# A change to a kernel

A Trainium2 kernel in raw Bass. Each change is traced through the code before it is run; then its result is given, and at the end why.

## The inputs

From the reference program:

~~~python
D_MODEL = 1024
BATCH = 1
SEQ = 512
DEPTH = 2
CHUNK = 64
RMS_EPS = 1e-6
DN_WIDTH = D_MODEL // 2
DN_DHEAD = 128
DN_HEADS = DN_WIDTH // DN_DHEAD
DN_CONV = 4
SA_WIDTH = D_MODEL // 4
SA_DHEAD = 64
SA_HEADS = SA_WIDTH // SA_DHEAD
SA_DKV = SA_DHEAD
IDX_HEADS = 4
IDX_DHEAD = 64
IDX_TOPK_MAX = 256
Q_BLOCK = 128
HG_WIDTH = D_MODEL // 4
HG_DHEAD = 64
HG_HEADS = HG_WIDTH // HG_DHEAD
D_MIX = DN_WIDTH + SA_WIDTH + HG_WIDTH
D_FF = 2816
FFN_CONV = 3
SPLIT_SIZES = (DN_WIDTH, DN_WIDTH, DN_WIDTH, DN_WIDTH, DN_HEADS, DN_HEADS,
               SA_WIDTH, SA_DKV, SA_DKV, IDX_HEADS * IDX_DHEAD, IDX_DHEAD, IDX_HEADS,
               HG_WIDTH, HG_WIDTH, HG_WIDTH, HG_WIDTH)
D_IN = sum(SPLIT_SIZES)
SPLIT_POINTS = tuple(int(p) for p in np.cumsum(SPLIT_SIZES)[:-1])
HEAD_DIM = 64
LRU_WIDTH = D_MODEL // 2
LRU_BLOCKS = LRU_WIDTH // HEAD_DIM
SB_HEADS = D_MODEL // 256
FOX_HEADS = D_MODEL // 256
SB_WIDTH = SB_HEADS * HEAD_DIM
CONV_WIDTH = 4
LRU_C = 8.0
def setup_inputs(seed=0):
    out = dict(first_inputs(seed))
    for name, value in second_inputs(seed + 1).items():
        if name != "x":
            out[name + "_2"] = value
    return out
def setup_inputs(seed=0):
    import zlib
    import numpy as np
    out = dict(_drawn_inputs(seed))
    spreads = {}
    factors = {'hg_lb': 7.337,
     'hg_norm': 2.996,
     'b_fgate_2': 34.216,
     'conv_b_2': 2.889,
     'b_rgate_2': 57.214,
     'b_igate_2': 32.888,
     'g_qk_2': 3.513}
    for name, (base, spread) in spreads.items():
        noise = np.random.default_rng([zlib.crc32(name.encode()), seed]).standard_normal(out[name].shape)
        drawn = base * np.exp(spread * noise) if base else spread * noise
        out[name] = __import__('jax').numpy.asarray(drawn.astype(out[name].dtype))
    for name, factor in factors.items():
        out[name] = (out[name] * factor).astype(out[name].dtype)
    return out
~~~

## The kernel

This version passes the check below. Parts that the changes do not touch are left out, as marked.

~~~python
import math
from contextlib import ExitStack
import concourse.bass as bass
import numpy as np
from concourse import mybir
F32 = mybir.dt.float32
F32R = mybir.dt.float32r
U32 = mybir.dt.uint32
ALU = mybir.AluOpType
AF = mybir.ActivationFunctionType
AX = mybir.AxisListType
P = 128
T = 512
D = 1024
KT = 8
NF = 22
HGROUPS = (6, 6, 5, 5)
# ... lines 18 to 48 left out
    at, out = 0, []
# ... lines 50 to 56 left out
    for g, (at, n) in enumerate(groups):
# ... lines 58 to 61 left out
def slab_plan(parts):
    out = []
    for kind, l, j in parts:
# ... lines 65 to 70 left out
        else:
            up, down, at = ("ffn_w_up", "ffn_w_down", (l,)) if kind == "ffn1" else ("w_ffn_up_2", "w_ffn_down_2", (l, j // 2))
# ... lines 73 to 80 left out
    where, at = {}, 0
# ... lines 82 to 92 left out
for _name, _n in [("ident", P), ("ones", P), ("bones", P), ("cumU", P), ("cumL", P), ("negL", P), ("negU", P),
                  ("mL", P), ("mU", 6 * P), ("negC", P), ("past", P), ("cmask", T), ("one", 1), ("eps", 1),
# ... lines 95 to 98 left out
def constants():
    c = np.zeros((P, NCONST), np.float32)
    def put(name, a):
        at, n = CONSTS[name]
# ... lines 103 to 105 left out
    same = r // 64 == s // 64
    put("ident", r == s)
# ... lines 108 to 114 left out
    put("mL", low[0])
    put("mU", np.concatenate([m.T for m in low], 1))
# ... lines 117 to 123 left out
def pack(inputs, parts):
    a = {k: np.asarray(v) for k, v in inputs.items()}
    plan = slab_plan(parts)
    w = np.zeros((max(len(plan), 1), P, KT, P), np.float32)
    for i, (name, at, k0, kn, runs) in enumerate(plan):
# ... lines 129 to 135 left out
    def put(name, l, v):
        prm[:v.shape[0], where[name, l]:where[name, l] + v.shape[1]] = v
    def cols(v):
        return v.reshape(-1, P).T
    for l in range(LAYERS):
# ... lines 141 to 150 left out
        for name in ("dn_a_log", "dn_dt_bias"):
            put(name, l, np.broadcast_to(a[name][l], (P, 4)))
    put("c_2", 0, cols(a["c_2"][0]))
    gates = np.zeros((LAYERS, P, 8, P), np.float32)
    for l in range(LAYERS):
        for g, name in enumerate(("w_rgate_2", "w_igate_2")):
            for j in range(8):
                s = slice(64 * (j % 2), 64 * (j % 2) + 64)
# ... lines 159 to 167 left out
HALF = (slice(0, T // 2), slice(T // 2, T))
# ... lines 169 to 179 left out
def ready(*tokens):
    return max([t[2] for t in flat(tokens)], default=0.0) + HOP
def width(ap):
    n = 1
    for s in ap.shape[1:]:
        n *= s
    return n
class Queue:
    def __init__(self, sem):
        self.sem, self.count, self.todo, self.met, self.free = sem, 0, [], {}, 0.0
    def add(self, emit, after, us):
        start, waits = self.free, []
        for sem, value, at in flat(after):
            start = max(start, at + HOP)
            if self.met.get(sem.name, 0) < value:
                self.met[sem.name] = value
                waits.append((sem, value))
        self.free = start + us
        self.count += 1
        self.todo.append((waits, emit, self.sem, 1))
        return (self.sem, self.count, self.free)
    def add_dma(self, emit, after, sem, value, us):
        start, waits = self.free, []
        for s, v, at in flat(after):
            start = max(start, at + HOP)
            if self.met.get(s.name, 0) < v:
                self.met[s.name] = v
                waits.append((s, v))
        self.free = start + us
        self.todo.append((waits, emit, sem, 16))
        return (sem, value, self.free + 2.0)
    def add_plain(self, emit, us):
        self.free += us
        self.todo.append(([], emit, None, 0))
# ... lines 214 to 220 left out
class Banks:
# ... lines 222 to 225 left out
    def take(self):
        while not self.idle:
            if self.lender and len(self.lender.idle) > 2:
                return self.lender.idle.pop(0)
            yield None
        return self.idle.pop(0)
    def give(self, bank, *tokens):
        self.home[bank.name].idle.append((bank, list(tokens)))
def program(nc, x, w, prm, cst, gates, ada, out, parts=PARTS):
    where, ncol = column_map()
    plan = slab_plan(parts)
    with ExitStack() as ctx:
        def sb(name, shape, dt=F32, scope=ctx):
            return scope.enter_context(nc.sbuf_tensor(name, shape, dt))
        def sem(name):
            return ctx.enter_context(nc.semaphore(name))
        SP, PE, ACT, DVE, POOL = (Queue(sem(f"s_{n}")) for n in ("sp", "pe", "act", "dve", "pool"))
# ... lines 243 to 247 left out
        hh = sb("hh", [P, KT, T], F32R)
# ... lines 249 to 261 left out
        main, side = Banks(ps[:3]), Banks(ps[3:])
        def C(name, i=0):
            at, n = CONSTS[name]
            return csts[:, at:at + n] if n <= P or name == "cmask" else csts[:, at + i * P:at + (i + 1) * P]
# ... lines 266 to 272 left out
                loaded[0] = sets[0]
        def act(o, i, func, *after, scale=1.0, bias=0.0, accum=None):
            table(func)
            us = 0.09 + width(o) / 1200 + 0.09 * (not isinstance(scale, float)) + 0.09 * (not isinstance(bias, float))
            if accum is None:
                return ACT.add(lambda e: e.activation(o, i, func, bias=bias, scale=scale), after, us)
            return ACT.add(lambda e: e.activation(o, i, func, bias=bias, scale=scale, accum_out=accum), after, us + 0.1)
        def tt(o, a, b, op, *after):
            return DVE.add(lambda e: e.tensor_tensor(o, a, b, op), after, 0.1 + width(o) / 960)
        def stt(o, a, s, b, op0, op1, *after):
            return DVE.add(lambda e: e.scalar_tensor_tensor(o, a, s, b, op0, op1), after, 0.13 + width(o) / 960)
        def ts(o, a, s1, s2, op0, op1, *after):
            if op1 is None:
                return DVE.add(lambda e: e.tensor_scalar(o, a, s1, None, op0), after, 0.13 + width(o) / 1900)
            return DVE.add(lambda e: e.tensor_scalar(o, a, s1, s2, op0, op1), after, 0.13 + width(o) / 1900)
        def vcopy(o, a, *after):
            return DVE.add(lambda e: e.tensor_copy(o, a), after, 0.1 + width(o) / 1200)
        def recip(o, a, *after):
# ... lines 291 to 299 stand in the diff
            us = 0.0
            for o, a, b, _, _ in items:
                n = width(b)
                us += 0.213 * max(n, 256) / 512 if b.dtype == F32R else max(n, a.shape[-1]) / 600
            def emit(e):
                for o, a, b, first, last in items:
                    r = e.matmul(o, a, b, start=first, stop=last)
                return r
            return PE.add(emit, after, us)
        def tr(items, *after):
            def emit(e):
                for o, a, i in items:
                    r = e.transpose(o, a, i)
                return r
            return PE.add(emit, after, 0.11 * len(items))
        def paced(f, n):
            def go(*a, **k):
                yield ready(*a[n:])
# ... lines 318 to 324 stand in the diff
        hfree = [[None, None] for _ in range(KT)]
        hbusy = {}
        have = {}
        live = []
        def need(*keys):
            for k in keys:
                while k not in have:
                    yield None
            return [have[k] for k in keys]
        class Weights:
            loads = splits = uses = 0
            ring = [(whi[i], wlo[i], [[], []]) for i in range(NSPLIT)]
            place = {}
            cut = set()
            held = {}
            landed = {}
            raw_free = {}
            room = []
# ... lines 343 to 359 left out
            def split(self):
# ... lines 361 to 369 left out
                cuts = [slice(0, n // 2), slice(n // 2, n)] if s in self.cut else [slice(0, n)]
                t1 = [act(hi[:, c], r[:, c], AF.Copy, t, free if len(cuts) == 1 else free[i]) for i, c in enumerate(cuts)]
                t2 = [tt(lo[:, c], r[:, c], hi[:, c].bitcast(F32), ALU.subtract, t, a) for c, a in zip(cuts, t1)]
                self.raw_free[s] = t2[-1]
                self.landed[s] = [[t1[0], t1[-1]], t2[-1]]
# ... lines 375 to 395 left out
            def free(self, s, t, early=None):
                hi, lo, _ = self.held.pop(s)
                if s not in self.place:
                    self.ring.append((hi, lo, [early or t, t]))
# ... lines 400 to 407 left out
        def product(bank, slab, rhs_hi, rhs_lo, toks, kts, c, *after):
            _, hi, lo, t_hi, t_lo = slab
            for k in range(kts):
                a = hi[:, k * P:(k + 1) * P]
                mm([(bank[:, c], a, rhs_hi(k)[:, c], k == 0, False), (bank[:, c], a, rhs_lo(k)[:, c], False, False)],
# ... lines 413 to 415 left out
            for k in range(0, kts, 2):
                ks = range(k, min(k + 2, kts))
                t = mm([(bank[:, c], lo[:, i * P:(i + 1) * P], rhs_hi(i)[:, c], False, i == kts - 1) for i in ks], t_lo)
                yield 0.0
            return t
        def project(rhs_hi, rhs_lo, toks, kts):
            bank, free = yield from main.take()
            slab = W.use()
            t = yield from product(bank, slab, rhs_hi, rhs_lo, toks, kts, slice(0, T), free)
# ... lines 425 to 435 left out
        def opening():
            out = []
            for n in range(BEGIN):
# ... lines 439 to 441 left out
                out.append((bank, W.use(), free))
            for h, c in enumerate(HALF):
                for k in range(KT):
                    while htok[k][h] is None:
                        yield None
                    b = slice(k * P, (k + 1) * P)
                    last = k == KT - 1
                    done = []
                    for bank, (_, hi, lo, t_hi, t_lo), free in out:
                        done.append(mm([(bank[:, c], hi[:, b], hh[:, k, c], k == 0, False), (bank[:, c], hi[:, b], hl[:, k, c], False, False),
# ... lines 452 to 461 left out
        def closing(tail, rhs_hi, rhs_lo, toks, kts, evac, then):
            table(AF.Ln)
            main.lender = side
            for n in range(KT - tail):
                bank, t = yield from project(rhs_hi, rhs_lo, toks, kts)
                main.give(bank, evac(n, bank, slice(0, T), None, t))
            slabs = []
            for h, c in enumerate(HALF):
                for n in range(tail):
                    bank, free = yield from main.take()
                    if h == 0:
                        slabs.append(W.use())
# ... lines 474 to 487 left out
                live.append([0.0, then(h)])
# ... lines 489 to 492 left out
        class Stats:
            def __init__(self):
                self.n, self.acc, self.last = [0, 0], [None, None], [None, None]
            def add(self, src, half, *after):
                hs = (0, 1) if half is None else (half,)
                c = slice(0, T) if half is None else HALF[half]
                i = self.n[hs[0]]
                free = [sq_free.get((h, "a" if i == 0 else i % 2)) for h in hs]
                dst = (sqa if i == 0 else sqb[i % 2])[:, c]
                t = act(dst, src, AF.Square, *after, free, scale=1.0 / 32)
                a = t
                if 0 < i < KT - 1:
                    a = ptt(sqa[:, c], dst, sqa[:, c], ALU.add, t, [self.acc[h] for h in hs])
                for h in hs:
                    self.n[h] += 1
                    if i < KT - 1:
                        self.acc[h] = a
                        if i:
                            sq_free[h, i % 2] = a
                    else:
                        self.last[h] = t
                return t
        def rstd(st, h):
# ... lines 516 to 518 left out
            t = mm([(bank[:, c], C("ones"), sqa[:, c], True, False), (bank[:, c], C("ones"), sqb[(KT - 1) % 2][:, c], False, True)],
# ... lines 520 to 523 left out
            return act(rs[:, c], rs[:, c], AF.Exp, t, scale=-0.5)
        def split_hi(i, src, *after, shift=None, half=None):
            c = slice(0, T) if half is None else HALF[half]
            free = hfree[i] if half is None else hfree[i][half]
            if shift is None:
                return act(hh[:, i, c], src, AF.Copy, *after, free)
            return act(hh[:, i, c], src, AF.Identity, *after, free, bias=shift)
        def split_lo(i, src, a, *after, shift=None, half=None):
            c = slice(0, T) if half is None else HALF[half]
# ... lines 533 to 670 left out
        def ffn(kind, l, j, then, beside):
            scope = ExitStack()
            ns = max(HGROUPS) * 2
# ... lines 674 to 704 left out
            def conv(i, tile, bank, t, dst, *after):
                x_ = dx[i]
# ... lines 707 to 816 left out
        def everyone():
            return [(q.sem, q.count, q.free) for q in (PE, ACT, DVE, POOL) if q.count]
        def blocks(ap, n=4):
            return ap.rearrange("p (b c) -> p b c", b=n)
        def spread(ap, n=4):
            return ap.unsqueeze(1).broadcast_to([ap.shape[0], n, ap.shape[1]])
        def B(i):
            return slice(i * P, (i + 1) * P)
        def H(i):
            return slice(64 * i, 64 * i + 64)
        def mixer1(l, then):
# ... lines 828 to 837 left out
            glt = sb(f"glt{l}", [P, 6, 8], F32, scope)
# ... lines 839 to 852 left out
            V, QV, KD, QKT = ([u(6 * h + i) for h in range(4)] for i in range(4))
            WQ = [u(6 * h + 4, 2).rearrange("p a b -> p (a b)") for h in range(4)]
            WORK = [(24, 25, 26, 27), (28, 29, 30, 31), (24, 25, 26, 27), (28, 29, 30, 31)]
# ... lines 856 to 861 left out
            VTOK = NEG[:, 1280:1536].rearrange("p (b d) -> p b d", b=4)
# ... lines 863 to 866 left out
            def conv_in(key, bank, t):
                yield from get(*([conv_free[0]] if conv_free[0] else []))
                b = scaled(XC, bank, slice(0, P), t, evict, *([hv[conv_free[0]]] if conv_free[0] else []))
                main.give(bank, b)
                conv_free[0] = "c" + key
                live.append([ready(b), conv(key, b)])
            def conv(key, b):
# ... lines 874 to 876 left out
                b = yield from xact(dst, XC, AF.Copy, b, arena, scale=w4(3))
                for k in (1, 2, 3):
                    b = yield from xstt(dst[:, k:], XC[:, 0:T - k], w4(3 - k), dst[:, k:], ALU.mult, ALU.add, b)
                hv["c" + key] = b
                if c == 2:
                    qkv = u(6 * h, 3)
                    yield ready(b)
                    hv["qkv", h] = act(qkv, qkv, AF.Silu, *(hv[f"c{x_}{h}"] for x_ in "qkv"))
            def plain(dst, free=arena, func=None, wait=()):
                def go(key, bank, t):
                    yield from get(*wait)
                    a = scaled(dst, bank, slice(0, P), t, free, *(hv[k] for k in wait))
# ... lines 889 to 891 left out
            def ki_in(key, bank, t):
                a = scaled(KI[0:64, :], bank, slice(0, 64), t, arena)
                b = scaled(KI[64:128, :], bank, slice(0, 64), t, arena)
                c = scaled(KB[64:76, :], bank, slice(64, 76), t, arena)
# ... lines 896 to 899 left out
            def kv_in(key, bank, t):
                yield from get("scored", "rows_read")
                a = scaled(KB[0:64, :], bank, slice(0, 64), t, arena)
                b = scaled(KI[64:128, :], bank, slice(64, 128), t, hv["scored"])
                c = scaled(KB[64:128, :], bank, slice(0, 64), t, hv["rows_read"])
                main.give(bank, c)
                hv["k"], hv["v"] = [a, c], b
            evac = {"ki": ki_in, "kv": kv_in}
# ... lines 908 to 918 left out
            def scalars():
# ... lines 920 to 922 left out
                t = tr([(bank[:, b * 12:b * 12 + 12], KB[64:76, B(b)], C("ident")[64:76, 64:76]) for b in range(4)], t, f)
                hv["rows_read"] = t
                t = vcopy(tk[:, :, :], bank[:, 0:48].rearrange("p (b c) -> p b c", b=4), t, arena)
                side.give(bank, t)
                hv["wi"] = ts(wi.rearrange("p (b c) -> p b c", b=4), tk[:, :, 0:4], 1.0 / 16, None, ALU.mult, None, t, arena)
                a = ts(yb[:, :, 0:4], tk[:, :, 4:8], -1.0, None, ALU.mult, None, t, arena)
                b = tt(yb[:, :, 4:8], tk[:, :, 8:12], spread(col("dn_dt_bias", l, 0, 4)), ALU.add, t, arena)
                t = yield from xact(sp[:, :, :], yb[:, :, :], AF.Abs, a, b, arena)
                t = yield from xact(sp[:, :, :], sp[:, :, :], AF.Exp, t, scale=-1.0)
                t = yield from xact(sp[:, :, :], sp[:, :, :], AF.Ln, t, bias=C("one"))
                t = yield from xstt(sp[:, :, :], yb[:, :, :], 0.0, sp[:, :, :], ALU.max, ALU.add, t)
                e = act(ea[:, :], col("dn_a_log", l, 0, 4), AF.Exp, t_in, arena)
                g = yield from xstt(gtok.rearrange("p (b c) -> p b c", b=4), sp[:, :, 4:8], -1.0, spread(ea[:, :]), ALU.mult, ALU.mult, t, e)
                yield ready(g)
                bank, f = yield from side.take()
                p = mm([(bank[:, 0:16], C("cumU"), gtok, True, True), (bank[:, 16:32], C("cumL"), gtok, True, True)], g, f)
                a = ts(gneg, bank[:, 0:16], -1.0, None, ALU.mult, None, p, arena)
                b = tt(gpb.rearrange("p (b c) -> p b c", b=4), bank[:, 0:16].rearrange("p (b c) -> p b c", b=4), sp[:, :, 0:4], ALU.subtract, p, t)
# ... lines 941 to 943 left out
                e = act(beta.rearrange("p (b c) -> p b c", b=4), sp[:, :, 0:4], AF.Exp, t, scale=-1.0)
                hv["tok"] = [g, a, b, c, d, e]
            def scores():
                yield from get("qi0", "qi1", "ki", "wi")
                t0 = DVE.add(lambda e: e.memset(NEG[:, 0:128], 0.0), [arena], 0.2)
                hv["neg", 0] = DVE.add(lambda e: e.memset(NEG[0:64, 64:128], -BIG), [t0], 0.2)
                rl, rfree = [sqa, sqb[0]], [arena, arena]
                tin = [hv["qi0"], hv["qi1"], hv["ki"], hv["wi"]]
                for blk in (3, 2, 1):
                    n = (blk + 1) * P
                    sc = NEG[:, NOFF[blk]:NOFF[blk] + n]
                    for hh in range(4):
                        yield ready(tin)
                        bank, f = yield from side.take()
                        p = mm([(bank[:, 0:n], QI[hh // 2][H(hh % 2), B(blk)], KI[H(hh % 2), 0:n], True, True)], tin, f)
# ... lines 959 to 964 left out
                        else:
                            t = yield from xstt(sc, rl[r][:, 0:n], s, sc, ALU.mult, ALU.add, a, t)
                        rfree[r] = t
                    t = DVE.add(lambda e, s=sc, n=n: e.memset(s[0:64, n - 64:n], BARRED), [t], 0.1)
                    hv["score", blk] = t
                hv["scored"] = [p, rfree]
            def choose(blk):
# ... lines 972 to 975 left out
                for i in range(TOPK // 8):
                    yield ready(t)
                    t = DVE.add(lambda e: e.max(m, sc), [t, arena], us)
                    yield ready(t)
                    t = DVE.add(lambda e: e.match_replace(sc, m, sc, PICKED), [t], us)
                hv["neg", blk] = yield from xts(sc, sc, PICKED, -BIG, ALU.not_equal, ALU.mult, t)
            def dn_head(h):
                v, q, k, Tm = V[h], QV[h], KD[h], QV[h]
                tmp, e1, e2, Um = (u(i) for i in WORK[h])
# ... lines 985 to 991 left out
                for x_, bias in ((k, 0.0), (q, C("lnq"))):
                    t = yield from xact(tmp, x_, AF.Square, tin, t_tmp)
                    yield ready(t)
                    bank, f = yield from side.take()
                    t = mm([(bank[:, :], C("ones"), tmp, True, True)], t, f)
                    t = yield from xact(tmp, bank[:, :], AF.Ln, t, bias=C("eps"))
                    side.give(bank, t)
                    t = yield from xact(tmp, tmp, AF.Exp, t, scale=-0.5, bias=bias)
                    t_tmp = tq = yield from xtt(x_, x_, tmp, ALU.mult, t)
                    if x_ is k:
                        tk_ = t_tmp
                yield ready(tok)
                bank, f = yield from side.take()
                p = mm([(bank[:, B(b)], gtok[:, b * 4 + h:b * 4 + h + 1].broadcast_to([P, P]), C("cumU"), True, True)
                        for b in range(4)], tok, f)
                a = yield from xtt(blocks(e1), spread(C("negL")), blocks(bank[:, :]), ALU.subtract, p, wf)
                b = yield from xtt(blocks(e2), spread(C("negU")), blocks(bank[:, :]), ALU.add, p, wf)
                c = yield from xact(tmp, bank[:, :], AF.Exp, p, a, b, t_tmp)
                side.give(bank, a, b, c)
                for i in range(4):
                    t1 = yield from xact(e1[:, B(i)], e1[:, B(i)], AF.Exp, a, bias=gpb[:, i * 4 + h:i * 4 + h + 1])
# ... lines 1013 to 1019 stand in the diff
                    t2 = yield from xact(e2[:, B(i)], e2[:, B(i)], AF.Exp, b, bias=gneg[:, i * 4 + h:i * 4 + h + 1])
                yield ready(tq, tk_)
                bank, f = yield from side.take()
                p = mm([(bank[:, B(b_)], k[:, B(b_)], q[:, B(b_)], True, True) for b_ in range(4)], tk_, tq, f)
                t_qk = yield from xtt(QKT[h], bank[:, :], e2, ALU.mult, p, t2, arena)
                side.give(bank, t_qk)
                pair = lambda x_, r: x_.rearrange("p (n r c) -> p n r c", r=2, c=64)[:, :, r, :]
# ... lines 1027 to 1035 stand in the diff
                t_U = yield from xact(Um, bank[:, :], AF.Copy, p, wf)
                side.give(bank, t_U)
                hv["dn1", h] = [tk_, d, g, t_qk, tok]
                live.append([0.0, dn_rest(h, tmp, e2)])
# ... lines 1040 to 1054 stand in the diff
                        bank, f = yield from side.take()
                        p = tr([(bank[:, B(b)], Um[:, B(b)], C("ident")) for b in range(4)], t_U, f)
                        t_T = yield from xact(Tm, bank[:, :], AF.Copy, p, y_free)
                        side.give(bank, t_T)
                yield from get(("rest", h))
                t_kd, t_bk, t_bv = hv["rest", h]
                yield ready(t_U, t_bk)
                bank, f = yield from side.take()
                p = mm([(bank[:, B(b)], e2[:, B(b)], Um[:, B(b)], True, True) for b in range(4)], t_U, t_bk, f)
                for r in range(2):
                    t_w = yield from xact(wq[:, :, r, r, :], pair(bank[:, :], r), AF.Copy, p, scale=-1.0)
                side.give(bank, t_w)
                yield ready(t_U, t_bv)
                bank, f = yield from side.take()
                p = mm([(bank[:, B(b)], Um[:, B(b)], bv[:, B(b)], True, True) for b in range(4)], t_U, t_bv, f)
                t_u = yield from xact(V[h], bank[:, :], AF.Copy, p, y_free)
                side.give(bank, t_u)
                hv["work", h] = [p, t_m]
                hv["dn", h] = [d, g, t_qk, t_kd, t_w, t_u]
            def dn_rest(h, tmp, e2):
# ... lines 1075 to 1078 left out
                p = tr([(bank[:, B(b_)], v[:, B(b_)], C("ident")) for b_ in range(4)], tin, f)
                hv["v_read", h] = p
                for i in range(4):
                    t_bv = yield from xact(bv[:, B(i)], bank[:, B(i)], AF.Copy, p, d, g, scale=beta[:, i * 4 + h:i * 4 + h + 1])
# ... lines 1083 to 1085 left out
                p = tr([(bank[:, B(b_)], k[:, B(b_)], C("ident")) for b_ in range(4)], tk_, f)
                for i in range(4):
                    t_kd = yield from xts(KD[h][:, B(i)], bank[:, B(i)], begl[:, i * 4 + h:i * 4 + h + 1], None, ALU.mult, None, p, tok)
                for i in range(4):
                    t_bk = yield from xact(e2[:, B(i)], bank[:, B(i)], AF.Copy, p, t_kd, t_qk, scale=beg[:, i * 4 + h:i * 4 + h + 1])
                side.give(bank, t_kd, t_bk)
                hv["rest", h] = [t_kd, t_bk, t_bv]
            def dn_scan(i):
# ... lines 1094 to 1096 left out
                two = lambda x_: x_.rearrange("p (h v) -> p h v", h=2)
# ... lines 1098 to 1103 left out
                for n in range(8):
                    p_, mine, other, cols = n // 2, H(n % 2), H(1 - n % 2), H(n)
                    if n:
                        yield ready(t_S)
                        bo, f = yield from side.take()
                        p = mm([(bo[:, B(j)], WQ[h][:, B(n)], S[:, j, :], True, True) for j, h in enumerate(hs)], t_S, tin, f)
                        t_u = yield from xtt(uu[mine], two(bo[mine, 0:256]), vv[mine, :, B(p_)], ALU.add, p, u_free[n % 2])
                        a = act(O[other, p_], two(bo[other, 0:256]), AF.Copy, p, t_u, tin)
# ... lines 1112 to 1118 left out
                    if n < 7:
                        p2 = mm([(bk[:, B(j)], KD[h][mine, B(p_)], ur(j), True, True) for j, h in enumerate(hs)], t_u, tin, f)
                    u_free[n % 2] = p = mm([(bk[other, B(2 + j)], QKT[h][mine, cols], ur(j), True, True) for j, h in enumerate(hs)], t_u, tin, f)
                    if n < 7:
                        for j, h in enumerate(hs):
                            if n:
                                t_S = yield from xstt(S[:, j, :], S[:, j, :], glt[:, h, n:n + 1], bk[:, B(j)], ALU.mult, ALU.add, p2, p, t_S)
                            else:
                                t_S = yield from xcopy(S[:, j, :], bk[:, B(j)], p2, p, tin)
                    if n:
                        a = yield from xtt(O[other, p_], two(bk[other, 256:512]), O[other, p_], ALU.add, p, a)
                    else:
                        a = yield from xcopy(O[other, p_], two(bk[other, 256:512]), p, tin)
                    side.give(bk, a, t_S)
                hv["scan", i] = [a, O]
            def dn_out(h):
                (ta, O), = yield from get(("scan", h // 2))
# ... lines 1136 to 1138 left out
                p = tr([(bank[:, B(b)], O[:, b, h % 2, :], C("ident")) for b in range(4)], ta, f)
                sw = lambda x_, r: x_.rearrange("p (n r c) -> p n r c", r=2, c=64)[:, :, r, :]
                for r in range(2):
                    t_o = yield from xact(sw(o, r), sw(bank[:, :], 1 - r), AF.Copy, p)
# ... lines 1143 to 1146 left out
                t = mm([(bank[:, :], C("ones"), tmp, True, True)], t, f)
                t = yield from xact(tmp, bank[:, :], AF.Ln, t, bias=C("eps"), scale=1.0 / P)
                side.give(bank, t)
                t = yield from xact(tmp, tmp, AF.Exp, t, scale=-0.5)
                t = yield from xstt(o, o, col("dn_norm", l), tmp, ALU.mult, ALU.mult, t, t_o)
                yield from get("gates", f"z{h}")
                t = yield from xtt(o, o, z, ALU.mult, t, hv["gates"])
# ... lines 1154 to 1156 left out
            def gates():
                keys = ["z0", "z1", "z2", "z3", "cg0", "cg1"]
                yield from get(*keys)
                for g in (GATE[4], GATE[5], u(38, 2), u(40, 2)):
                    t = yield from xact(g, g, AF.Silu, *(hv[k] for k in keys))
                hv["gates"] = t
            def bounds():
                h0, h1 = col("hg_lb", 0, 0, 2), col("hg_lb", 1, 0, 2)
                lb, rest, lnrest, d = (lbs[:, i, :] for i in range(4))
                t = tt(d, h1, h0, ALU.subtract, t_in, arena)
                a = act(lb, d, AF.Abs, t)
                a = act(lb, lb, AF.Exp, a, scale=-1.0)
                a = act(lb, lb, AF.Ln, a, bias=C("one"))
                b = stt(lnrest, d, 0.0, lb, ALU.max, ALU.add, a)
                b = ts(lnrest, lnrest, -1.0, None, ALU.mult, None, b)
                c = stt(lb, d, 0.0, lb, ALU.min, ALU.subtract, b)
                c = act(lb, lb, AF.Exp, c)
                d = act(rest, lnrest, AF.Exp, b)
                hv["lb"] = [b, c, d]
            def hgrn(j):
                W2 = evict if j else arena
                yield from get("lb", f"cf{j}", f"cq{j}", f"ci{j}")
# ... lines 1179 to 1185 stand in the diff
                if l == 0:
                    t = yield from xstt(KL, f_, 0.0, QL, ALU.min, ALU.subtract, t2, W2)
                    b0 = 0.0
                else:
                    lb, rest, lnrest = (lbs[:, i, j:j + 1] for i in range(3))
                    a = yield from xts(VT, f_, 0.0, None, ALU.min, None, hv[f"cf{j}"], W2)
                    a = yield from xact(VT, VT, AF.Exp, a)
                    b = yield from xts(E, E, lb, lb, ALU.mult, ALU.add, t2, hv["lb"])
                    b = yield from xstt(E, VT, rest, E, ALU.mult, ALU.add, a, b)
                    a = yield from xts(VT, E, 2.0 ** -40, None, ALU.is_lt, None, b)
                    c = yield from xts(KL, VT, 2.0 ** 62 - 1.0, 1.0, ALU.mult, ALU.add, a, W2)
                    b = yield from xtt(E, E, KL, ALU.mult, b, c)
                    b = yield from xact(E, E, AF.Ln, b)
                    b = yield from xstt(E, VT, -62.0 * math.log(2.0), E, ALU.mult, ALU.add, a, b)
                    t = yield from xtt(KL, E, QL, ALU.subtract, b, c, t2)
                    b0 = lnrest
                tB = yield from xscan(Bc, C("cmask"), KL, ALU.mult, ALU.add, t, W2)
                a = yield from xstt(f_, f_, 0.0, QL, ALU.max, ALU.add, t, t2)
                tk_ = yield from xact(f_, f_, AF.Exp, a, hv["lb"], scale=-1.0, bias=b0)
# ... lines 1205 to 1211 stand in the diff
                a = a0 = yield from xtt(QL, k, QL, ALU.mult, a, tk_)
                yield ready(a)
                bank, f = yield from side.take()
                p = tr([(bank[:, B(b)], QL[:, B(b)], C("ident")) for b in range(4)], a, f)
                tkd = yield from xact(KDT, bank[:, :], AF.Copy, p, W2)
                side.give(bank, tkd)
                ql_free = p
                bank, f = yield from side.take()
                p = tr([(bank[:, B(b)], iv[:, B(b)], C("ident")) for b in range(4)], hv[f"ci{j}"], f)
# ... lines 1221 to 1246 stand in the diff
                    bank, f = yield from side.take()
# ... lines 1248 to 1256 stand in the diff
                    nb = T // (2 * m)
                    bv_ = Bc.rearrange("p (n c) -> p n c", n=nb)
                    ref = bv_[:, :, m - 1:m].broadcast_to([P, nb, m])
                    eq = E[:, 0:256].rearrange("p (n c) -> p n c", n=nb)
                    ek = E[:, 256:512].rearrange("p (n c) -> p n c", n=nb)
# ... lines 1262 to 1278 stand in the diff
                yield ready(tA, tqd)
                bank, f = yield from side.take()
# ... lines 1281 to 1289 stand in the diff
                hv["hg", j] = [p, t, tA, tS]
                if j:
                    fetch(l, hv["hg", 1])
            def hgrn_out(j):
                yield from get(("hg", j), f"cg{j}")
                o, tmp = HGQ[j], HGF[j]
                t = yield from xact(tmp, o, AF.Square, hv["hg", j])
                yield ready(t)
                bank, f = yield from side.take()
                t = mm([(bank[:, :], C("bones"), tmp, True, True)], t, f)
                t = yield from xact(tmp, bank[:, :], AF.Ln, t, bias=C("eps"), scale=1.0 / 64)
                side.give(bank, t)
                t = yield from xact(tmp, tmp, AF.Exp, t, scale=-0.5)
                t = yield from xstt(o, o, col("hg_norm", l), tmp, ALU.mult, ALU.mult, t)
                yield from get("gates")
                t = yield from xtt(o, o, GATE[4 + j], ALU.mult, t, hv["gates"])
                yield from get("w_in")
                yield from split_h(6 + j, o, t)
                hv["o", 6 + j] = True
            def values():
                t, = yield from get("v")
                bank, f = yield from side.take()
                p = tr([(bank[:, H(b)], KI[64:128, B(b)], C("ident")[64:128, 64:128]) for b in range(4)], t, f)
                tv = yield from xact(VTOK, bank[:, 0:256].rearrange("p (b d) -> p b d", b=4), AF.Copy, p, arena)
                side.give(bank, tv)
                hv["vtok"] = [tv, p]
            def dsa(jj):
# ... lines 1317 to 1319 left out
                tv = hv["vtok"]
                prf, ptf = hv["scored"], tv
                smf = [arena, arena]
                for blk in range(4):
# ... lines 1324 to 1327 left out
                    for hh in range(2):
                        yield ready(hv["neg", blk], prf)
                        bank, f = yield from side.take()
                        p = mm([(bank[:, 0:n], BQ[jj][H(hh), B(blk)], KB[H(hh), 0:n], True, True)], hv[f"bq{jj}"], hv["k"], f)
                        mx, nb, sm_, ri = (sm[:, 2 * jj + hh, i:i + 1] for i in range(4))
                        pr = PR[hh][:, 0:n]
                        yield ready(p)
                        t = DVE.add(lambda e, o=pr, a=bank[:, 0:n], b=neg, c=mx: e.tensor_tensor_reduce(
                            o, a, b, 1.0, -3.0e38, ALU.add, ALU.max, c), [p, prf, smf[hh], hv["neg", blk]], 0.1 + n / 960)
                        side.give(bank, t)
                        t = yield from xts(nb, mx, -0.125, None, ALU.mult, None, t)
                        t = yield from xact(pr, pr, AF.Exp, t, scale=0.125, bias=nb, accum=sm_)
# ... lines 1340 to 1343 left out
                    for s in range(blk + 1):
                        yield ready(tp_)
                        bank, f = yield from side.take()
                        p = tr([(bank[:, B(hh)], PR[hh][:, B(s)], C("ident")) for hh in range(2)], tp_, f)
                        t = yield from xact(PT, bank[:, 0:256], AF.Copy, p, ptf)
# ... lines 1349 to 1351 left out
                        ptf = p = mm([(bo[H(hh), 0:P], VTOK[:, s, :], PT[:, B(hh)], s == 0, s == blk) for hh in range(2)], t, tv, fo)
                    b = yield from xact(BQ[jj][:, B(blk)], bo[:, 0:P], AF.Copy, p)
# ... lines 1354 to 1357 left out
            for g in (scalars(), scores(), *[dn_scan(i) for i in range(2)],
                      *[dn_head(h) for h in range(4)], choose(3), choose(2), choose(1), hgrn(0), hgrn(1), values(), dsa(0), dsa(1),
                      gates(), *[hgrn_out(j) for j in range(2)], *[dn_out(h) for h in range(4)]):
                live.append([0.0, g])
# ... lines 1362 to 1371 left out
            def evac_y(n, bank, c, half, t):
                d = tt(y[n][:, c], bank[:, c], y[n][:, c], ALU.add, t, ytok[n])
# ... lines 1374 to 1379 left out
            for n in range(KT):
                bank, t = yield from h_project(OUT1[0], 4)
                d = act(y[n], bank[:, :], AF.Copy, t, done)
# ... lines 1383 to 1389 left out
        def mixer2(l, then):
# ... lines 1391 to 1408 left out
            Q = {"s": [u(0), u(1)], "f": [u(2), u(3)]}
            K = {"s": [u(4), u(5)], "f": [u(6), u(7)]}
            VT = {c: u(i, 2).rearrange("p a (b v) -> p (a b) v", b=2) for c, i in (("s", 8), ("f", 10))}
# ... lines 1412 to 1417 left out
            FD = [[u(48), rs[:, :]], [tp[2][:, :], sqa[:, :]]]
# ... lines 1419 to 1421 left out
            def attn_in(key, bank, t):
                c, w_, j = key[0], key[1], int(key[2])
                if w_ == "v":
                    a = act(VR[j], bank[:, :], AF.Copy, t, vr_free[j])
                else:
                    dst = (Q if w_ == "q" else K)[c][j]
                    a = act(dst, bank[:, :], AF.Copy, t, arena, scale=0.125 if key[:2] == "sq" else 1.0)
                main.give(bank, a)
                hv[key] = a
                if w_ == "v":
                    live.append([ready(a), values(c, j)])
                return
                yield
            def values(c, j):
                bank, f = yield from side.take()
                p = tr([(bank[:, B(b)], VR[j][:, B(b)], C("ident")) for b in range(4)], hv[f"{c}v{j}"], f)
                vr_free[j] = p
                a = yield from xact(VT[c][:, :, B(j)], blocks(bank[:, :]), AF.Copy, p, arena)
# ... lines 1440 to 1447 left out
            def lx_in(key, bank, t):
                j = int(key[2])
                w4 = lambda k: col("conv_w_2", l, j * 4 + k)
                b = act(X[j], bank[:, :], AF.Identity, t, arena, scale=w4(3), bias=col("conv_b_2", l, j))
                for k in (1, 2, 3):
                    b = stt(X[j][:, k:], bank[:, 0:T - k], w4(3 - k), X[j][:, k:], ALU.mult, ALU.add, b)
# ... lines 1454 to 1457 left out
            def lg_in(key, bank, t):
                a = act(Y[int(key[2])], bank[:, :], AF.Copy, t, arena)
# ... lines 1460 to 1470 left out
            def decay():
# ... lines 1472 to 1474 left out
                t = act(la, la, AF.Exp, t, scale=-1.0)
                t = act(la, la, AF.Ln, t, bias=C("one"))
                a = ts(c8, v, -1.0, 0.0, ALU.mult, ALU.max, t_in, arena)
                a = tt(n8, c8, la, ALU.add, a, t, arena)
                b = ts(c8, n8, -8.0, None, ALU.mult, None, a)
                c = ts(n8, n8, 8.0, None, ALU.mult, None, a, b)
                hv["decay"] = [b, c]
            def lru_gates(j):
                tx, = yield from get(f"lx{j}")
                t = []
                for i, (dst, b) in enumerate(((R[j], "b_rgate_2"), (I[j], "b_igate_2"))):
                    yield ready(tx, gt)
                    bank, f = yield from side.take()
                    p = mm([(bank[:, :], GW[:, 4 * i + j, :], X[j], True, True)], tx, gt, f)
                    t.append((yield from xts(dst, bank[:, :], col(b, l, j), None, ALU.add, None, p, arena)))
                    side.give(bank, t[i])
                hv["gate", j] = [p, t]
            def lru():
                t, *_ = yield from get(*[("gate", j) for j in range(4)], "decay")
                t = [hv["gate", j] for j in range(4)]
                t1 = yield from xact(u(27, 4), u(27, 4), AF.Sigmoid, t)
                t2 = act(u(31, 4), u(31, 4), AF.Sigmoid, t)
                yield ready(t1)
                ta = [act(A_[j], R[j], AF.Exp, t1, hv["decay"], arena, scale=lam[:, 1, j:j + 1]) for j in range(4)]
                th = [act(R[j], R[j], AF.Tanh, ta[j], scale=lam[:, 2, j:j + 1]) for j in range(4)]
                ti, tv = [], []
# ... lines 1501 to 1534 left out
            def weigh(c, jj, blk, PR, toks, ptf):
                tv = hv[f"{c}t{jj}"]
# ... lines 1537 to 1608 left out
            def fox_norm(w_, j):
                x_, = yield from get(f"f{w_}{j}")
                tmp, x_ = FD[j][w_ == "k"], (Q if w_ == "q" else K)["f"][j]
# ... lines 1612 to 1620 left out
            def fox(jj):
# ... lines 1622 to 1626 left out
                for blk in range(4):
# ... lines 1628 to 1631 left out
                    mx, nb, s_, ri = ([sm[:, 2 * jj + hh, i:i + 1] for hh in two] for i in range(4))
# ... lines 1633 to 1770 left out
def kernel(**inputs):
# ... lines 1772 to 1776 left out
    for name in _NAMES:
        a = np.ascontiguousarray(packed[name])
        arrays[f"in_{name}"] = a
        args.append(nc.dram_tensor(f"in_{name}", a.shape, mybir.dt.from_np(a.dtype), kind="ExternalInput").ap())
    args.append(nc.dram_tensor("out_x", (P, KT, T), F32, kind="ExternalOutput").ap())
# ... lines 1782 to 1785 left out
~~~

## The check

Each version is built for the chip and then run in the instruction-level simulator with its race detector on. The run must end, and the outputs must be finite and agree with the reference within bounds. A version can fail by a data race, a semaphore race, a deadlock, NaN or inf, wrong values, a read of memory that it has not written, or a refusal by the build. The simulator fills memory that was never written with NaN and refuses most reads of bytes that still belong to an earlier tile. The race detector takes semaphore waits and drains, with what follows from them, as order. Queue order serves between TensorE's matmuls and transposes, except in the row-tile case below; on another engine it does not order a compute instruction's write after an earlier compute instruction's read, whatever the distance. It also counts as data races, when nothing orders them, two engines on one PSUM bank and 32-partition quadrant, reads included; two matmuls from different row tiles of one tiling mode into one bank and quadrant; and two Pool instructions in which different Q7 cores both read or both write the same 16 partitions, the cores being counted from each operand's start partition. A wait on an engine's compute instruction covers its earlier compute instructions. Most reads of SBUF or PSUM bytes last written under another tensor's name are refused, padding included.

## Change 1, to the kernel above

~~~diff
--- before.py
+++ after.py
@@ -291,9 +291,13 @@
             return DVE.add(lambda e: e.reciprocal(o, a), after, 0.07 + width(o) / 160)
         def scan(o, d0, d1, op0, op1, *after):
             return DVE.add(lambda e: e.tensor_tensor_scan(o, d0, d1, 0.0, op0, op1), after, 0.13 + width(o) / 960)
-        def pick(o, mask, a, *after):
-            m = mask.unsqueeze(1).broadcast_to([P, o.shape[1], mask.shape[1]]).bitcast(U32)
-            return DVE.add(lambda e: e.copy_predicated(o, m, a), after, 0.13 + width(o) / 960)
+        def pick(o, mask, a, m, up, *after):
+            def part(x_, n):
+                return x_.rearrange("p (b n c) -> p b n c", b=n, c=2 * m)[:, :, :, m * up:m * up + m]
+            o = part(o, 4)
+            a = part(a, 4) if a.shape[-1] == T else a.rearrange("p (b n c) -> p b n c", b=4, c=m)
+            k = part(mask, 1).broadcast_to(o.shape).bitcast(U32)
+            return DVE.add(lambda e: e.copy_predicated(o, k, a), after, 0.13 + width(o) / 960)
         def ptt(o, a, b, op, *after):
             return POOL.add(lambda e: e.tensor_tensor(o, a, b, op), after, 0.15 + width(o) / 470)
         def mm(items, *after):
@@ -318,7 +322,7 @@
                 return f(*a, **k)
             return go
         xact, xtt, xstt, xts, xcopy, xrecip, xscan, xpick = (paced(f, n) for f, n in (
-            (act, 3), (tt, 4), (stt, 6), (ts, 6), (vcopy, 2), (recip, 2), (scan, 5), (pick, 3)))
+            (act, 3), (tt, 4), (stt, 6), (ts, 6), (vcopy, 2), (recip, 2), (scan, 5), (pick, 5)))
         t_prm = SP.add_dma(lambda e: e.dma_start(prms[:, :], prm), [], s_in[0], 16, 1.2)
         xtok = []
         htok = [[None, None] for _ in range(KT)]
@@ -1013,7 +1017,7 @@
                 yield ready(tk_)
                 bank, f = yield from side.take()
                 p = mm([(bank[:, B(b)], k[:, B(b)], k[:, B(b)], True, True) for b in range(4)], tk_, f)
-                t_m = yield from xtt(e1, bank[:, :], e1, ALU.mult, p, t1)
+                t_m = yield from xstt(e1, bank[:, :], -1.0, e1, ALU.mult, ALU.mult, p, t1)
                 side.give(bank, t_m)
                 g = yield from xcopy(glt[:, h, :], tmp[:, 63::64], c, arena)
                 for i in range(4):
@@ -1027,9 +1031,9 @@
                 wq = WQ[h].rearrange("p (n r s c) -> p n r s c", r=2, s=2, c=64)
                 for r in range(2):
                     d = yield from xtt(wq[:, :, r, 1 - r, :], pair(q, r), pair(tmp, r), ALU.mult, tq, c, arena)
-                M, Ym = e1, v
-                t = yield from xstt(blocks(Tm), blocks(M), -1.0, spread(C("mL")), ALU.mult, ALU.mult, t_m, d, p)
-                t_T = yield from xtt(blocks(Tm), blocks(Tm), spread(C("ident")), ALU.add, t)
+                M, Ym = e1, v[:, 0:256]
+                t = yield from xact(blocks(Tm), spread(C("ident")), AF.Copy, d, p)
+                t_T = yield from xpick(Tm, C("mL"), M, 1, 0, t_m, t)
                 yield ready(t_T)
                 bank, f = yield from side.take()
                 p = tr([(bank[:, B(b)], Tm[:, B(b)], C("ident")) for b in range(4)], t_T, f)
@@ -1040,15 +1044,17 @@
                 yield from get(("v_read", h))
                 y_free = hv["v_read", h]
                 for i in range(1, 6):
+                    m = 1 << i
+                    up = lambda b: Um[:, B(b)].rearrange("p (n c) -> p n c", c=2 * m)[:, :, m:2 * m]
                     yield ready(t_U)
                     bank, f = yield from side.take()
-                    p = mm([(bank[:, B(b)], M[:, B(b)], Um[:, B(b)], True, True) for b in range(4)], t_U, t_m, f)
-                    t = yield from xact(Ym, bank[:, :], AF.Copy, p, y_free, scale=-1.0)
+                    p = mm([(bank[:, H(b)], M[:, B(b)], up(b), True, True) for b in range(4)], t_U, t_m, f)
+                    t = yield from xact(Ym, bank[:, 0:256], AF.Copy, p, y_free)
                     side.give(bank, t)
                     yield ready(t)
                     bank, f = yield from side.take()
-                    y_free = p = mm([(bank[:, B(b)], Tm[:, B(b)], Ym[:, B(b)], True, True) for b in range(4)], t, t_T, f)
-                    t_U = yield from xpick(blocks(Um), C("mU", i), blocks(bank[:, :]), p, t_U)
+                    y_free = p = mm([(bank[:, H(b)], Tm[:, B(b)], Ym[:, H(b)], True, True) for b in range(4)], t, t_T, f)
+                    t_U = yield from xpick(Um, C("mU", i), bank[:, 0:256], m, 1, p, t_U)
                     side.give(bank, t_U)
                     if i < 5:
                         yield ready(t_U)
@@ -1179,7 +1185,7 @@
                 f_, q, iv = HGF[j], HGQ[j], HGI[j]
                 E, QL, KL, Bc, VT, KDT, S1 = HW[j]
                 A0, A1 = KDT, iv
-                SS = S1.rearrange("p (n v) -> p n v", n=8)
+                SS = S1[:, 0:448].rearrange("p (v n) -> p v n", n=7)
                 t = yield from xact(E, f_, AF.Abs, hv[f"cf{j}"], W2)
                 t = yield from xact(E, E, AF.Exp, t, scale=-1.0)
                 t2 = yield from xact(QL, E, AF.Ln, t, W2, bias=C("one"))
@@ -1205,7 +1211,8 @@
                 k = f_
                 tq = hv[f"cq{j}"]
                 e = yield from xact(E, Bc, AF.Exp, tB, t)
-                tgl = yield from xcopy(glt[:, 4 + j, :], E[:, 63::64], e, arena)
+                tgl = yield from xcopy(glt[:, 4 + j, 1:], E[:, 127::64], e, arena)
+                tgl = [tgl, DVE.add(lambda e_: e_.memset(glt[:, 4 + j, 0:1], 0.0), [arena], 0.1)]
                 bl = blocks(Bc, 8)
                 a = yield from xtt(blocks(QL, 8), bl[:, :, 63:64].broadcast_to([P, 8, 64]), bl, ALU.subtract, tB, a)
                 a = yield from xact(QL, QL, AF.Exp, a)
@@ -1221,26 +1228,17 @@
                 tv = yield from xact(VT, bank[:, :], AF.Copy, p, t, W2)
                 iv_free = p
                 side.give(bank, tv)
-                z = DVE.add(lambda e: e.memset(SS[:, 0, :], 0.0), [W2], 0.1)
+                gl = yield from xact(QL[:, 0:448].rearrange("p (v n) -> p v n", n=7), glt[:, 4 + j, 0:7].unsqueeze(1).broadcast_to([P, 64, 7]),
+                                     AF.Copy, tgl, ql_free)
                 yield ready(tv, tkd)
-                kv = []
+                bank, f = yield from side.take()
+                by_col = bank[:, 0:448].rearrange("p (v n) -> p v n", n=7)
+                p = [tkd, tv, f]
                 for r in range(2):
-                    bank, f = yield from side.take()
-                    ns = range(r, 7, 2)
-                    p = mm([(bank[:, B(n // 2)], KDT[H(r), B(n // 2)], VT[H(r), B(n // 2)], True, True) for n in ns], tkd, tv, f)
-                    kv.append((bank, p))
-                kv_read = [kv[0][1], kv[1][1]]
-                tS = [z, tgl]
-                for n in range(7):
-                    bank, p = kv[n % 2]
-                    t = []
-                    for r in (H(0), H(1)):
-                        c = slice(n // 2 * P + r.start, n // 2 * P + r.stop)
-                        t.append(stt(SS[r, n + 1, :], SS[r, n, :], glt[r, 4 + j, n:n + 1], bank[r, c], ALU.mult, ALU.add, p, tS, W2))
-                    tS = t
-                    yield ready(t)
-                side.give(kv[0][0], tS)
-                side.give(kv[1][0], tS)
+                    kv_read = p = mm([(by_col[H(hh), :, n], KDT[H(r), B(n // 2)][:, H(hh)], VT[H(r), B(n // 2)][:, H(hh)], True, True)
+                                      for n in range(r, 7, 2) for hh in range(2)], p)
+                tS = yield from xscan(S1[:, 0:448], QL[:, 0:448], bank[:, 0:448], ALU.mult, ALU.add, p, gl, W2)
+                side.give(bank, tS)
                 AT = [A0, A1]
                 tA = [None, None]
                 for hh in range(2):
@@ -1248,9 +1246,7 @@
                     p = mm([(bank[:, B(b)], k[H(hh), B(b)], q[H(hh), B(b)], True, True) for b in range(4)], tk_, tq, f)
                     tA[hh] = yield from xtt(blocks(AT[hh]), blocks(bank[:, :]), spread(C("ident")), ALU.mult, p, W2, kv_read if hh == 0 else iv_free)
                     side.give(bank, tA[hh])
-                z1 = DVE.add(lambda e: e.memset(QL, 0.0), [ql_free], 0.5)
-                z2 = DVE.add(lambda e: e.memset(KL, 0.0), [tB], 0.5)
-                pfree = [z1, z2]
+                pfree = [tS, tB]
                 efree = [tgl, a0]
                 for i in range(5, -1, -1):
                     m = 1 << i
@@ -1262,17 +1258,17 @@
                     a = yield from xtt(eq, bv_[:, :, m:2 * m], ref, ALU.subtract, tB, efree)
                     b = yield from xtt(ek, ref, bv_[:, :, 0:m], ALU.subtract, tB, efree)
                     a = yield from xact(E, E, AF.Exp, a, b)
-                    up = lambda x_: x_.rearrange("p (n c) -> p n c", n=nb)[:, :, m:2 * m]
+                    up = q.rearrange("p (n c) -> p n c", n=nb)[:, :, m:2 * m]
                     lo = lambda x_: x_.rearrange("p (n c) -> p n c", n=nb)[:, :, 0:m]
-                    c = yield from xtt(up(QL), up(q), eq, ALU.mult, a, tq, pfree)
+                    c = yield from xtt(QL[:, 0:256].rearrange("p (n c) -> p n c", n=nb), up, eq, ALU.mult, a, tq, pfree)
                     d = yield from xtt(lo(KL), lo(k), ek, ALU.mult, a, tk_, pfree)
                     efree = [c, d]
                     yield ready(d)
                     for hh in range(2):
                         bank, f = yield from side.take()
-                        p = mm([(bank[:, B(b)], KL[H(hh), B(b)], QL[H(hh), B(b)], True, True) for b in range(4)], c, d, f)
+                        p = mm([(bank[:, H(b)], KL[H(hh), B(b)], QL[H(hh), H(b)], True, True) for b in range(4)], c, d, f)
                         pfree = p
-                        tA[hh] = yield from xpick(blocks(AT[hh]), C("mU", i), blocks(bank[:, :]), p, tA[hh])
+                        tA[hh] = yield from xpick(AT[hh], C("mU", i), bank[:, 0:256], m, 1, p, tA[hh])
                         side.give(bank, tA[hh])
                 e = yield from xact(E, Bc, AF.Exp, tB, efree)
                 tqd = yield from xtt(QL, q, E, ALU.mult, e, tq, pfree)
@@ -1281,9 +1277,9 @@
                 items = []
                 for b in range(4):
                     for hh in range(2):
-                        for n in (2 * b, 2 * b + 1):
-                            items.append((bank[H(hh), H(n)], SS[H(hh), n, :], QL[H(hh), H(n)], n == 2 * b, False))
-                        items.append((bank[H(hh), B(b)], VT[:, B(b)][:, H(hh)], AT[hh][:, B(b)], False, True))
+                        items.append((bank[H(hh), B(b)], VT[:, B(b)][:, H(hh)], AT[hh][:, B(b)], True, False))
+                        for n in (2 * b, 2 * b + 1)[b == 0:]:
+                            items.append((bank[H(hh), H(n)], SS[H(hh), :, n - 1], QL[H(hh), H(n)], False, n == 2 * b + 1))
                 p = mm(items, tA, tS, tqd, tv, f)
                 t = yield from xact(q, bank[:, :], AF.Copy, p)
                 side.give(bank, t)
~~~

### Trace

1. Hunks.
- `pick`: takes `m, up`, builds 4-D views of out, data and mask; `xpick` pacing index 3→5.
- `t_m`: `e1` becomes −(bank·e1) through `xstt`.
- `Ym = v[:, 0:256]`; `Tm` is an ACT copy of `ident`, then a pick of `M` under `mL`.
- Doubling loop: the moving operand is `up(b)`, outputs are `bank[:, H(b)]`, `scale=-1.0` is dropped, the pick is compact.
- `SS` becomes `S1[:, 0:448]` as [p, v=64, n=7].
- `glt[:, 4+j, 1:]` comes from `E[:, 127::64]`; column 0 gets a memset.
- Memset `z` and the stt chain go. `gl` writes `QL[:, 0:448]`, both r groups of matmuls go to one bank, one `xscan` follows.
- Memsets `z1`, `z2` of `QL`, `KL` go; `pfree = [tS, tB]`.
- Level loop: compact `QL[:, 0:256]`, outputs `bank[:, H(b)]`, new pick.
- Final items reordered, reading `SS[.., :, n-1]`.

2. Pick views. `part` with c=2m needs 512 = 4·n·2m. For m=1, n=64; for m=32, n=2. The mask [P,128] gives [P,1,n,m], broadcast to [P,4,n,m]. Compact data 256 = 4·n·m gives the same n. These are three free dims. For `Tm`, `M` has width T and takes the `part` branch. All SBUF inputs start at partition 0, so the CopyPredicated partition rule holds. `paced` with n=5 skips `o, mask, a, m, up`, leaving tokens only.

3. `Tm` values. Old: ident − M·mL. New: ident, overwritten in even columns with the now negated `e1` where `mL` is set. The definition of `low` is left out. The printed HGRN code picks `mU` level i where the q column lies in the upper half `m:2m`. `mU` is the transpose of `low`, so `mL` (level 0) is set at odd row, even column. `up=0`, m=1 selects even columns, off the diagonal. The values agree.

4. `Tm` order. `Tm = QV[h]` is `q`. The ACT write waits on `d` and `p`. `p` is the k·q matmul; `d` is the last DVE read of `q`, and it covers the earlier one. The pick waits on `t_m` and `t`. The sign moved into `M` cancels the dropped `scale=-1.0`. No other reader of `e1` is printed after `t_m`.

5. Doubling loop. At i=1, m=2, `up(b)` is [128,32,2]; at i=5 it is [128,2,32]. Both give 64 columns into `H(b)`, columns 0..255. `up` is called within its own trip, so `m` is current. `Ym[:, H(b)]` holds M·U for the upper columns. `Tm·Ym` lands in the same compact order (b, n, c) that the pick unfolds. Lower columns were never picked, since `mU` is set only in upper columns. `Ym`'s write waits on `y_free` as before. `bank[:, 0:256]` is fully written before ACT or DVE reads it, and each reader waits on `p`.

6. `glt`. `E[:, 127::64]` gives columns 127, 191, …, 511: 7 values into columns 1..7, so column n is the decay of chunk n. The memset covers column 0, which is disjoint, and waits on `arena`. `gl` waits on both tokens. `efree = [tgl, a0]` nests a list. The body of `flat` is left out, but `hv["work"]` and `hv["scored"] = [p, rfree]` are already nested inside `after`.

7. Recurrence. Old: SS[n+1] = SS[n]·glt[n] + kv[n], SS[0] = 0. The scan computes state = d0·state + d1 from 0.0, in the form used for `tB` with `cmask`. With n innermost, n=0 multiplies the previous v's state by 0, giving kv[0], the old SS[1]. At n=3 it gives gl[3]·S'[2] + kv[3], the old SS[4]. At n=6 it gives the old SS[7]. So S'[n−1] is the old SS[n], matching the `n - 1` index. The carried state is finite because decays are at most 1, so 0·state is 0.

8. `gl` writes `QL` after `ql_free`, the transpose that read it. That transpose waited on `a0`, the DVE write. The scan waits on `gl`, `p` and `W2`. The first level's `c` overwrites `QL[:, 0:256]` after `pfree`, which holds `tS`, so the same-engine write after read is guarded.

9. Two row tiles in one bank. r=0 uses rows 0:64 and r=1 uses rows 64:128, both into `by_col`. The Trainium skill, PSUM — Partial Sum Buffer, states that different row tiles may not use one bank at once without synchronisation. Here `p` chains: trip 1's `mm(..., p)` waits on trip 0's token. `add` emits that wait even on PE's own semaphore, since `met` is below the new count. The increment sits on the group's last matmul. The Trainium skill, TensorE: Matmul & The Clock Gate, states that matmuls end in program order, so one increment covers the group. Within a group the row tile is the same, and hh changes the output quadrants and the operand columns.

10. Bank contents. Each matmul is start=stop with output stride 7 elements, 64 columns, largest column 63·7+6 = 447. The same PSUM page says the start flag clears bits, not data, and that strided outputs are slower but set bits on their columns. r=0 writes n=0,2,4,6 and r=1 writes n=1,3,5, on both partition halves, so all 448 columns are written. Out[k, v] for head hh equals the old diagonal block. `kv_read` is the r=1 token and covers r=0 for the `A0 = KDT` write.

11. Removed `z2`: does the level matmul read unwritten or harmful `KL`? The stationary `KL[H(hh), B(b)]` is 128 columns wide, and only the lower halves are rewritten per level. `KL` was fully written under that name by `t`: the stt at l=0, `E − QL` at l=1. The stale values are log-gates or earlier levels' products. They are finite even at saturation. A stale column affects only its own output row, which is an upper row that `mU` does not select. `d`'s write waits on `tB`, the scan that read `KL`.

12. Compact `QL`. Element (n, c) is at n·m + c with nb = 256/m, so block b spans columns 64b..64b+63, which is `H(b)`. This matches the pick's unfolding. The hh matmuls take separate banks. `pfree = p` covers both. `tqd` rewrites all of `QL` after `pfree`.

13. Final accumulation. For (b, hh), the start=True matmul writes `B(b)` on quadrants of `H(hh)`, clearing bits there and setting them for its 128 columns. The following SS matmuls add at `H(2b)` and `H(2b+1)`, inside `B(b)`. At b=0 only n=1 runs, and chunk 0's state was zero. At b=3, n=6,7 read S'[5], S'[6]. The next start clears only finished groups' bits, and hh=0 and hh=1 use different quadrants. K=64 matmuls in rows 0:64 write partitions 0:64, and rows 64:128 write 64:128, so among these K=64 matmuls no quadrant is shared across row tiles. The stationary `SS[H(hh), :, n-1]` is fp32 with a step of 7 elements along the partition, element-aligned, with partitions from dim 0. `S1[:, 448:]` is no longer read.

14. Weighing. No certain fault was found. The riskiest new access is the pair of row-tile groups in one bank, closed by `kv_read = p = mm(..., p)` waiting on the previous group. Next come the strided PSUM output and the 4-D predicated copy, whose shapes agree in steps 2 and 10. The forecast is that the version passes.

Verdict before the run: it passes the check (chance of passing: 80 in 100).

### Result

The version passed the check.

## Why change 1 passed

A near version failed with a data race:

~~~text
PsumBankConflict: PSUM bank conflict (core 0): PE WRITE(ps7) and the earlier PE WRITE(ps7) both use PSUM bank 7, partitions 0-31, and nothing orders them: the earlier instruction is PE instruction #405 and engine PE is only synchronized with PE instructions through #404. PSUM collision: two Tensor Engine matmuls from different row tiles (stationary operands at SBUF partitions 0 and 64, tiling mode 64x64) write the same PSUM bank quadrant (partitions 0-63 and 0-63) without ordering. The PE array runs different row tiles of one tiling mode concurrently; on trn2 this is NRT error 1004 (PSUM_COLLISION) at 4 or more fp32 columns per matmul and silently wrong sums at 1-2 columns.
[cut]
~~~

From that version to this one:

~~~diff
--- before.py
+++ after.py
@@ -1233,6 +1233,9 @@
                 yield ready(tv, tkd)
                 bank, f = yield from side.take()
-                kv_read = p = mm([(bank[H(hh), 0:448].rearrange("p (v n) -> p v n", n=7)[:, :, n], KDT[H(n % 2), B(n // 2)][:, H(hh)],
-                                   VT[H(n % 2), B(n // 2)][:, H(hh)], True, True) for n in range(7) for hh in range(2)], tkd, tv, f)
+                by_col = bank[:, 0:448].rearrange("p (v n) -> p v n", n=7)
+                p = [tkd, tv, f]
+                for r in range(2):
+                    kv_read = p = mm([(by_col[H(hh), :, n], KDT[H(r), B(n // 2)][:, H(hh)], VT[H(r), B(n // 2)][:, H(hh)], True, True)
+                                      for n in range(r, 7, 2) for hh in range(2)], p)
                 tS = yield from xscan(S1[:, 0:448], QL[:, 0:448], bank[:, 0:448], ALU.mult, ALU.add, p, gl, W2)
                 side.give(bank, tS)
~~~

The riskiest place is the new HGRN state step, which puts all seven chunk products into one PSUM bank. Even chunks take their stationary operand from `KDT` partitions 0:64 and odd chunks from 64:128. Each chunk writes both `H(0)` and `H(1)` of the bank, so both row tiles use every quadrant. The kernel before the change avoided this by taking one bank per `r`.

The rule is stated in the check and in the Trainium skill, PSUM — Partial Sum Buffer: different row tiles of one tiling mode may not use one bank and quadrant at once, and software must order them. Queue order does not do it.

The near version issued all 14 matmuls in one `mm`, with the row tile alternating as `H(n % 2)` and no wait between them. The message fits: stationary operands at SBUF partitions 0 and 64, both writing partitions 0-63 of bank 7, PE synchronized only through #404. The pair is likely `hh=0` of n=0 and n=1; the message does not name it.

The passing version groups by `range(r, 7, 2)`, 8 matmuls and then 6, and passes `p` on in `kv_read = p = mm(..., p)`. `Queue.add` emits the wait on PE's own semaphore, which the first group's last matmul increments. The strided operands passed in the simulator only; on a chip they are not run.

The trace in hindsight. Step 9 decided it: it named the two row tiles in one bank and closed the risk with the chained `p`, which is the line the near version lacked.

Step 3 inferred the layout of `mL` from the use of `mU`, because `low` is left out. Step 6 assumed `flat` handles nested lists, with its body left out. The pass settles both. It also settles, for the build and the simulator, the stride-7 PSUM output of step 10, the 4-D `copy_predicated` views of step 2, the strided stationary operand of step 13 and the stale `KL` columns of step 11.

To carry over. When a change merges matmuls of one tiling mode whose stationary operands start at different SBUF partitions into one PSUM bank and quadrant, check that they are grouped by row tile and that the later group waits on the semaphore of the earlier group's last matmul, or that an explicit drain stands between the groups.
